# A change to a kernel

A Trainium2 kernel in raw Bass. Each change is traced through the code before it is run; then its result is given, and at the end why.

## The inputs

From the reference program:

~~~python
D_MODEL = 1024
BATCH = 1
SEQ = 256
DEPTH = 2
CHUNK = 64
N_HEADS = 8
N_KV_HEADS = 2
HEAD_DIM = 64
ATTN_WIDTH = N_HEADS * HEAD_DIM
ROPE_DIM = HEAD_DIM // 4
ROPE_THETA = 500000.0
N_IDX_HEADS = 4
IDX_DIM = 64
TOPK_MAX = 256
Q_BLOCK = 128
SGU_CHUNK = 128
SGU_GROUPS = 8
SGU_WIDTH = D_MODEL - ATTN_WIDTH
SGU_GROUP_DIM = SGU_WIDTH // SGU_GROUPS
D_FF = -(-(8 * D_MODEL) // (3 * 256)) * 256
PLE_DIM = 256
ALPHA = (2 * DEPTH) ** 0.25
BETA = (8 * DEPTH) ** -0.25
LN_EPS = 1e-5
Q_COLS = N_HEADS * HEAD_DIM
KV_COLS = N_KV_HEADS * HEAD_DIM
IQ_COLS = N_IDX_HEADS * IDX_DIM
IK_COLS = IDX_DIM
IW_COLS = N_IDX_HEADS
IN_SPLITS = (Q_COLS, KV_COLS, KV_COLS, IQ_COLS, IK_COLS, IW_COLS, SGU_WIDTH, SGU_WIDTH)
IN_COLS = Q_COLS + 2 * KV_COLS + IQ_COLS + IK_COLS + IW_COLS + 2 * SGU_WIDTH
ROPE_THETA_2 = 10000.0
NORM_EPS = 1e-6
NEG_INF = -1e30
D_FF_2 = 4 * D_MODEL
MAX_POS_OFFSET = 4096
MLA_HEADS = 8
MLA_Q_RANK = 384
MLA_KV_RANK = 256
MLA_NOPE = 64
MLA_ROPE = 32
def setup_inputs(seed=0):
    out = dict(first_inputs(seed))
    for name, value in second_inputs(seed + 1).items():
        if name != "x":
            out[name + "_2"] = value
    return out
def setup_inputs(seed=0):
    import zlib
    import numpy as np
    out = dict(_drawn_inputs(seed))
    spreads = {}
    factors = {'sgu_b': 8.0,
     'sgu_ln_g': 8.0,
     'sgu_ln_b': 8.0,
     'norm_mix_2': 3.071,
     'mla_q_lat_norm_2': 8.0,
     'mla_kv_lat_norm_2': 5.66,
     'mla_q_norm_2': 8.0,
     'mla_k_norm_2': 8.0,
     'dil_q_norm_2': 8.0,
     'dil_k_norm_2': 8.0,
     'diff_q_norm_2': 8.0,
     'diff_k_norm_2': 8.0,
     'diff_lambda_2': 8.0,
     'diff_subln_2': 5.016,
     'moba_q_norm_2': 8.0,
     'moba_k_norm_2': 8.0}
    for name, (base, spread) in spreads.items():
        noise = np.random.default_rng([zlib.crc32(name.encode()), seed]).standard_normal(out[name].shape)
        drawn = base * np.exp(spread * noise) if base else spread * noise
        out[name] = __import__('jax').numpy.asarray(drawn.astype(out[name].dtype))
    for name, factor in factors.items():
        out[name] = (out[name] * factor).astype(out[name].dtype)
    return out
~~~

## The kernel

This version passes the check below. Parts that the changes do not touch are left out, as marked.

~~~python
import math
from contextlib import ExitStack
import numpy as np
import concourse.bass as bass
from concourse import mybir
F32 = mybir.dt.float32
BF16 = mybir.dt.bfloat16
I32 = mybir.dt.int32
ALU = mybir.AluOpType
ACT = mybir.ActivationFunctionType
X_ = mybir.AxisListType.X
# ... lines 12 to 19 stand in the diff
LAM = 0.8 - 0.6 * math.exp(-0.3)
C_ID, C_CM, C_TRI, C_INV, C_HPI, C_MH, C_ONE, C_END = 0, 128, 256, 384, 424, 425, 426, 554
B_ID, B_TRI, B_UP, B_TRI4, B_M4, B_TRI16, B_M16 = range(7)
K_ADAB, K_NRM, K_C, K_SGB, K_END = 0, 96, 128, 136, 152
SMALL = [("mla_q_lat_norm_2", 384), ("mla_kv_lat_norm_2", 256), ("mla_q_norm_2", 96), ("mla_k_norm_2", 96),
         ("dil_q_norm_2", 64), ("dil_k_norm_2", 64), ("diff_q_norm_2", 64), ("diff_k_norm_2", 64),
         ("diff_subln_2", 128), ("moba_q_norm_2", 64), ("moba_k_norm_2", 64), ("diff_lambda_2", 256)]
NSMALL = sum(n for _, n in SMALL)
ADA = [(0, c) for c in (0, 1, 2, 3, 6, 7, 8, 9, 4, 5, 10, 11)] + [(1, c) for c in (0, 1, 2, 3, 6, 7, 8, 9, 4, 5, 10, 11)]
def plan():
# ... lines 30 to 33 left out
    def ada(i, *cs):
        for c in cs:
            out.append(("ada_w_2", i, (0, 1024), [(c * 512, c * 512 + 512)]))
    halves = ((0, 512), (512, 1024))
    for i in range(2):
# ... lines 39 to 42 left out
        for c in range(12):
            if c < 11:
                all_rows("w_ffn_in", i, 1024, [(c * 256, c * 256 + 256), (DFF + c * 256, DFF + c * 256 + 256)])
            if 1 <= c <= 8:
                ada(*ADA[i * 8 + c - 1])
            if c:
                out.append(("w_ffn_out", i, (c * 256 - 256, c * 256), [(0, 1024)]))
    for i in range(2):
# ... lines 51 to 63 left out
        for c in range(9):
            if c < 8:
                all_rows("mlp_w1_2", i, 1024, (c * 512, c * 512 + 512))
            if i == 0 and c < 8:
                ada(*ADA[16 + c])
# ... lines 69 to 71 left out
def pieces(k, w):
    per = SLOT // w
    kt = k // 128
    return [(a, min(per, kt - a)) for a in range(0, kt, per)]
def width(cols):
    return sum(b - a for a, b in cols)
def total():
    return sum((r1 - r0) * width(cols) for _, _, (r0, r1), cols in plan())
class Events:
# ... lines 81 to 84 left out
    def up(self, kind, *keys):
        return self._signal(kind, keys, 1)
    def landed(self, kind, *keys):
        return self._signal(kind, keys, 16)
    def _signal(self, kind, keys, by):
        if kind not in self.sems:
            self.sems[kind] = self.semaphore("s_" + kind)
        n = self.count[kind] = self.count.get(kind, 0) + by
        for key in keys:
            assert self.value.setdefault((kind, key), n) == n, (kind, key)
        return self.sems[kind], by
    def at(self, kind, key):
        if (kind, key) not in self.value:
            return self.sems.get(kind), 1
        return self.sems[kind], self.value[kind, key]
# ... lines 100 to 108 left out
    def up(self):
        self.n += 1
        return self.events.up(self.kind, self.n)
    def at(self):
        return self.events.at(self.kind, self.n)
class Waits:
    def __init__(self, eng):
        self.eng, self.past = eng, {}
    def wait_ge(self, sem, value):
        if self.past.get(id(sem), 0) < value:
            self.eng.wait_ge(sem, value)
            self.past[id(sem)] = value
def program(nc, W, xd, xTd, pTd, posd, pos2d, colvd, cstd, cstbd, vecd, sgwd, smalld, out):
    with ExitStack() as ctx:
        def sb(name, shape, dt=F32):
# ... lines 124 to 132 stand in the diff
        MIX = sb("MIX", [128, 2, 1024])
        H = sb("H", [128, 2, 3072])
        GB = sb("GB", [128, 2, 1024])
        VEC = sb("VEC", [128, 3072])
        VG = VEC[:, 0:2048].rearrange("p (a n) -> p a n", a=2)
        MV = VEC[:, 2048:3072].rearrange("p (t n) -> p t n", t=2)
        E = sb("E", [128, 2, 1024])
        PET = sb("PET", [128, 2, 768])
        SCR = sb("SCR", [128, 1024])
        SQ = sb("SQ", [128, 512])
        ACC = sb("ACC", [128, 2, 512])
        with nc.sbuf_tensor("TB", [128, 4, 2, 2, 64], F32) as TB:
            pass
        PTH = sb("PTH", [128, 2, 256], F32R)
        PTL = sb("PTL", [128, 2, 256], F32R)
        cst = sb("cst", [128, C_END])
        cstb = sb("cstb", [128, 7 * 128], BF16)
        selb = sb("selb", [128, 2, 256], BF16)
        small = sb("small", [128, NSMALL])
        colv = sb("colv", [128, K_END])
# ... lines 153 to 159 stand in the diff
        lam = sb("lam", [128, 2])
        with nc.sbuf_tensor("T", [128, 16, 256], F32) as T:
            pass
        HTH = sb("HTH", [128, 8, 256], F32R)
        HTL = sb("HTL", [128, 8, 256], F32R)
# ... lines 165 to 179 left out
        for nm, n in SMALL:
            at_ = sum(sm[k].shape[1] for k in sm)
# ... lines 182 to 185 left out
        def tok(t):
            return slice(t * 128, t * 128 + 128)
        def stationary(name, kt, t):
            if name == "x":
                return XTH[:, kt, tok(t)], XTL[:, kt, tok(t)]
            if name == "p":
                return PTH[:, kt, tok(t)], PTL[:, kt, tok(t)]
            return HTH[:, name + kt, tok(t)], HTL[:, name + kt, tok(t)]
        order = []
        def do(part, *args):
            order.append((part, args))
        free = [(b, []) for b in range(8)]
        def take():
            return free.pop(0)
        def give(b, *events):
            free.append((b, list(events)))
        chunks = plan()
        seq, later = [], []
        off = 0
        for n, (name, i, (r0, r1), cols) in enumerate(chunks):
            w = width(cols)
            for a, c in pieces(r1 - r0, w):
                it = dict(name=name, layer=i, chunk=n, a=a, n=c, w=w, off=off, col=cols[0][0])
                off += 128 * c * w
                if name == "ada_w_2":
                    later.append(it)
                else:
                    seq.append(it)
                    if later:
# ... lines 215 to 238 stand in the diff
                        cur["acc"] += 1
# ... lines 240 to 253 stand in the diff
                a, layer, c, n, _ = ada_done.pop(0)
                f = cur["sum"]
                cur["sum"] += 1
                b, fr = take()
                do("sum", f, a, layer, c, n, b, fr)
                mod_w.setdefault((layer, c // 2), []).append(("mod", f))
                acc_free[a] = [("sum", f)]
                give(b, ("mod", f))
        def chunk_items(name):
            while chunks[cur["chunk"]][0] == "ada_w_2":
                cur["chunk"] += 1
            assert chunks[cur["chunk"]][0] == name, (chunks[cur["chunk"]], name)
            its = [it for it in seq if it["chunk"] == cur["chunk"]]
            cur["chunk"] += 1
            return its
        def linear(name, lhs, after, evac, touter=False, mid=None, guard=None, pad=(0, 0)):
            its = chunk_items(name)
            w, kts = its[0]["w"], its[-1]["a"] + its[-1]["n"]
            g = uid()
            ps = [take(), None]
            def slot(it, t):
                b, fr = ps[t]
# ... lines 276 to 284 stand in the diff
                        while guard is not None and not guard():
                            yield
                        if mid:
                            mid()
                        ps[1] = take()
                    for it in its:
                        slot(it, t)
                        if t and it is its[0]:
                            advance(1)
                        if it is not its[-1]:
                            yield
                    evac(t, ps[t][0], ("mm", (g, t)))
                advance()
# ... lines 298 to 301 left out
            for it in its:
                advance()
                for t in range(2):
                    slot(it, t)
                if it is not its[-1]:
                    yield
            for t in range(2):
                evac(t, ps[t][0], ("mm", (g, t)))
            flush()
            yield
        def linear2(name, lhs, after, evacs, mid, pad=(0, 0)):
            ia, ib = chunk_items(name), chunk_items(name)
            assert len(ia) == 2 and len(ib) == 2
            advance()
            ps = [[take(), None], [take(), None]]
            gs = uid(), uid()
            def slot(it, c, t):
                b, fr = ps[c][t]
                its = (ia, ib)[c]
                do("mm", it, t, lhs, [(b, 0, it["w"], (gs[c], t) if it is its[-1] else None)], it is its[0],
                   it is its[-1], after[t] if it is its[0] else [], fr if it is its[0] else [],
                   pad[t] if it is ia[0] and c == 0 else 0)
            for t in range(2):
                if t:
                    ps[0][1], ps[1][1] = take(), take()
# ... lines 327 to 333 stand in the diff
                        mid()
                evacs[0](t, ps[0][t][0], ("mm", (gs[0], t)))
# ... lines 336 to 347 stand in the diff
            yield
        def run(gen):
            for _ in gen:
                pass
        def partial(name, parts, ps, first, last, evac=None):
            its = []
            for lhs, after in parts:
                its += [(it, lhs, after) for it in chunk_items(name)]
            g = uid()
            def one(n, t):
                it, lhs, after = its[n]
                end = last and n == len(its) - 1
# ... lines 360 to 373 stand in the diff
                        one(n, t)
                    evac(t, [("mm", (g, t, c)) for c in range(2)])
                advance()
            flush()
            return ("mm", its[-1][0]["id"])
        def alt():
            cur["turn"] += 1
            return "act" if cur["turn"] % 3 else "dve"
        def turn(srcs, after, dst, rows=128, pad=0):
            outs = []
            for a in range(0, len(srcs), 4):
                part = srcs[a:a + 4]
                b, fr = take()
                g, eng = uid(), alt()
                do("turn", g, part, dst(a, len(part)), rows, b, eng, after, fr, 0 if a else pad)
# ... lines 389 to 391 left out
        def turn_halves(srcs, after, dh, dl, t, pad=0):
            outs = []
            for a in range(0, len(srcs), 4):
                part = srcs[a:a + 4]
                b, fr = take()
                g, n = uid(), len(part)
                do("halves", g, part, dh[:, a:a + n, tok(t)], dl[:, a:a + n, tok(t)], b, after, fr, 0 if a else pad)
# ... lines 399 to 401 left out
        def to_XT(src, n, after, t, pad=0):
            return turn_halves([src[:, t, k * 128:k * 128 + 128] for k in range(n)], after, XTH, XTL, t, pad)
        def col(n):
            if cur["col"] + n > 256:
                cur["col"] = 0
            c = cur["col"]
# ... lines 408 to 414 stand in the diff
                yield
                if steps:
                    for f in steps.pop(0):
                        f()
                    yield
# ... lines 420 to 428 left out
        def attention(units, scale, filler=None, steps=1, pads=(), first=0):
            n = len(units)
            def scores(u, pad):
                u["id"] = uid()
# ... lines 433 to 445 left out
                nseg = sum(len(cols) for _, _, cols, _ in u["ps"])
                u["mx"] = col(nseg)
                if u["joint"]:
                    u["m1"] = col(1)
                    u["jsums"] = None
                u["nb"] = col(1 if u["joint"] else nseg)
                i = u["i"] = cur["buf"] % 2
                cur["buf"] += 1
                if u["joint"]:
                    u["jsums"] = col(nseg)
                u["e_free"] = e_free[i]
                do("soft", u)
                for k, (b, *_) in enumerate(u["ps"]):
                    give(b, ("exp", (u["id"], k)))
                u["x"] = ("exp", (u["id"], len(u["ps"]) - 1))
                if u["diff"]:
                    u["r4"], u["c2"] = col(4), col(2)
                    do("differ", u)
                    u["x"] = ("differ", u["id"])
            def turns(u, pad):
                i = u["i"]
                u["t"] = turn([E[:, i, c:c + 128] for c in u["blocks"]], [u["x"]] + p_free[i],
                              lambda a, c: PET[:, i, a * 128:(a + c) * 128].rearrange("p (n q) -> p n q", n=c), 128, pad)
                e_free[i] = [u["t"][-1]]
            def values(u):
# ... lines 471 to 473 left out
                ok["op"] = ("pv", u["id"])
# ... lines 475 to 478 left out
            for k in range(n + 2):
# ... lines 480 to 485 left out
                if filler is not None:
# ... lines 487 to 490 left out
        def normalised(ok, dst, sums, nh, dv):
            def done():
                g = uid()
                b = ok["bank"][0]
                do("normalise", g, b, dst, sums, col(nh), nh, dv, ok["op"])
# ... lines 496 to 501 stand in the diff
        advance()
        do("x0", 1)
        do("setup")
        vec_free = [[], [], []]
# ... lines 506 to 509 left out
        def ln_tile(key, t, after, between=None):
            sts, mv = col(12), col(2)
# ... lines 512 to 518 left out
        def norm_tile(t, after):
            g = uid()
            ss = col(1)
# ... lines 522 to 525 left out
        def norm_mod(layer, k, after):
            assert len(mod_w[(layer, 3 * k)]) == 2 and len(mod_w[(layer, 3 * k + 1)]) == 2
# ... lines 528 to 539 left out
        def turn_T(srcs, after, base, t, rows=128, pad=0):
            return turn(srcs, after, lambda a, c: T[0:rows, base + a:base + a + c, tok(t)], rows, pad)
        for i in range(2):
# ... lines 543 to 570 left out
            for t in range(2):
                do("rope_in", i, t, hw[t] + mix_free[t], list(scr["free"]))
                scr["free"] = [("kd", (i, t, 1))]
# ... lines 574 to 589 left out
            for rnd in range(8):
                mx8 = [col(8), col(8)]
# ... lines 592 to 597 left out
            scr["free"] = [("sel", (i, t)) for t in range(2)]
            run(fill)
            do("sgu_ln", i, gw, [col(1) for _ in range(2)], [col(1) for _ in range(2)], [col(1) for _ in range(2)],
               list(sq["free"]))
# ... lines 602 to 781 left out
        for i in range(2):
# ... lines 783 to 885 left out
            else:
                dw = [[[], []] for _ in range(6)]
                def part(cs_):
# ... lines 889 to 958 left out
            for t in range(2):
# ... lines 960 to 964 left out
                if i == 0:
                    for h in range(4):
                        segs = []
                        for gp in range(3):
# ... lines 969 to 973 left out
                            segs.append((T[bs:bs + 64, hd // 2, tok(t)], T[bs:bs + 64, 6 + hd // 2, 0:nk], nk, mk))
                        outs = [(h * 64, 64, [(gp * (t + 1) + kb, H[:, kb, 1536 + (gp * 4 + h) * 64:1600 + (gp * 4 + h) * 64])
                                              for gp in range(3) for kb in range(t + 1)])]
                        units.append(dict(banks=[segs[0:2], segs[2:3]], joint=True, diff=False, after=tw2, ok=ok,
                                          vafter=dw[2][0] + dw[2][1], sums=[SMd[t][:, h:h + 1]], outs=outs,
                                          blocks=[c * 128 for c in range(3 * (t + 1))]))
                else:
                    per = 4 // (t + 1)
                    for par in range(2):
                        hs = [par + 2 * j for j in range(4)]
                        for a in range(0, 4, per):
                            hh = hs[a:a + per]
                            segs = [(T[64 * par:64 * par + 64, 8 + h // 2, tok(t)],
# ... lines 987 to 990 left out
                            units.append(dict(banks=[segs], joint=False, diff=False, after=tw2, ok=ok,
# ... lines 992 to 1000 left out
            def put(t, b, done):
# ... lines 1002 to 1004 left out
                if t:
                    advance(1)
# ... lines 1007 to 1021 left out
            for c in range(9):
# ... lines 1023 to 1029 left out
                if c:
                    d = c - 1
                    los = []
                    for hf in range(2):
# ... lines 1034 to 1036 left out
                        do("ffn_turn", g, [GB[:, t, (d % 2) * 512 + (hf * 2 + kt) * 128:(d % 2) * 512 + (hf * 2 + kt) * 128 + 128]
                                           for kt in range(2) for t in range(2)], r2, b,
                           [("sq", (i, d, t)) for t in range(2)] + fr, ht_free[d % 2])
# ... lines 1040 to 1044 left out
                if c:
                    if acc4 is None:
# ... lines 1047 to 1051 left out
            if i == 0:
                mod, go = norm_mod(1, 0, [("tp", g), ("sq", (0, 7, 0)), ("sq", (0, 7, 1))])
            def last(t, done):
# ... lines 1055 to 1058 left out
                if t:
                    advance(1)
                if i == 0:
                    norm_tile(t, xg[t])
                else:
                    do("store", t, xg[t])
# ... lines 1065 to 1068 left out
        events = Events(sem)
        up, landed, at = events.up, events.landed, events.at
        def bc(src):
            return src.rearrange("(a n) -> a n", a=1).to_broadcast([128, src.shape[0]])
        def bank4(b, n=4, rows=128):
# ... lines 1074 to 1097 stand in the diff
            on = Waits(eng)
            own = Own(events, "pool_own")
            eng.dma_start(cst[:, :], cstd[:, :]).then_inc(*landed("cst", 0))
            eng.dma_start(posi[:, 0:2], posd).then_inc(*landed("pos", 0))
            eng.dma_start(posi[:, 2:4], pos2d).then_inc(*landed("pos2", 0))
            eng.dma_start(SCR[:, 0:896], cstbd[:, :]).then_inc(*landed("cstbf", 0))
            eng.dma_start(small[:, :], bc(smalld)).then_inc(*landed("small", 0))
            eng.dma_start(colv[:, :], colvd[:, :]).then_inc(*landed("colv", 0))
# ... lines 1106 to 1111 left out
            def load_vec(i, n, dst, r0, after):
                for e in after:
                    on.wait_ge(*at(*e))
                eng.dma_start(dst, bc(vecd[r0:r0 + 1024])).then_inc(*landed(f"vec{n % 3}", (i, n)))
            def load_sg(i, after):
                for e in after:
                    on.wait_ge(*at(*e))
                eng.dma_start(SGW, sgwd[i].rearrange("p (g t) -> p g t", g=8)).then_inc(*landed("sgw", i))
                eng.dma_start(PR, pTd[i].rearrange("p (k n) -> p k n", k=2)).then_inc(*landed("pT", i))
# ... lines 1121 to 1140 left out
            def tables(i, names, after):
                on.wait_ge(*at("trig", 0))
# ... lines 1143 to 1152 left out
            parts = dict(rsqrt=rsqrt, load_vec=load_vec, load_sg=load_sg, sgu_ln=sgu_ln, tables=tables)
            for part, args in order:
                if part in parts:
                    parts[part](*args)
        def tensor_program(eng):
# ... lines 1158 to 1162 left out
                    eng.matmul(banks[b][:, :], identb, cstb[:, 0:512], start=True, stop=True)
            def mm(it, t, lhs, outs, first, last, after, fr, pad):
                for e in fr:
                    on.wait_ge(*at(*e))
                busy(outs[0][0], pad)
# ... lines 1168 to 1175 stand in the diff
                        ps = banks[b][:, 0:cw]
                        eng.matmul(ps, xh, hi[:, j, c0:c0 + cw], start=first and j == 0, stop=False)
                        eng.matmul(ps, xh, lo[:, j, c0:c0 + cw], start=False, stop=False)
                        op = eng.matmul(ps, xl, hi[:, j, c0:c0 + cw], start=False, stop=last and j == n - 1)
                    keys = ([key] if key else []) + ([it["id"]] if t and o == len(outs) - 1 else [])
                    if keys:
                        op.then_inc(*up("mm", *keys))
            def total(f, a, layer, c, n, b, after):
# ... lines 1184 to 1186 left out
                on.wait_ge(*at("ada", (n, 3)))
# ... lines 1188 to 1190 left out
                op.then_inc(*up("sum", f))
            def turn(g, srcs, dst, rows, b, by, after, fr, pad):
# ... lines 1193 to 1201 left out
            def halves(g, srcs, dh, dl, b, after, fr, pad):
                turn(g, srcs, None, 128, b, None, after, fr, pad)
            def ffn_turn(g, srcs, r2, b, after, _):
                turn(g, srcs, None, 128, b, None, after, [], 0)
            def modulate(g, layer, k, t, a, HM, b, fr, after, _, __, pad):
                turn(g, [MIX[:, t, (a + j) * 128:(a + j) * 128 + 128] for j in range(4)], None, 128, b, None,
                     after[:-1], fr, pad)
            def sel_score(i, t, par, b, after, fr, _, pad):
# ... lines 1210 to 1215 left out
                for n_, h in enumerate((par, par + 2)):
                    op = eng.matmul(banks[b][:, n_ * nk:n_ * nk + nk], T[64 * par:64 * par + 64, 6 + h // 2, tok(t)],
# ... lines 1218 to 1228 left out
            def gain(g, layer, k, hf, buf, b, _, fr, __):
# ... lines 1230 to 1233 left out
                eng.matmul(banks[b][:, :], ones, buf, start=True, stop=True).then_inc(*up("gain_mm", g))
            def scores(u):
                for k, (b, fr, cols, segs) in enumerate(u["ps"]):
# ... lines 1237 to 1248 left out
                    op.then_inc(*up("score", (u["id"], k)))
            def values(u, b, fr):
# ... lines 1251 to 1260 left out
                op.then_inc(*up("pv", u["id"]))
            parts = dict(mm=mm, sum=total, turn=turn, halves=halves, ffn_turn=ffn_turn, modulate=modulate,
                         sel_score=sel_score, gating=gating, gain=gain, scores=scores, values=values)
            for part, args in order:
                if part in parts:
                    parts[part](*args)
        def scalar_program(eng):
            on = Waits(eng)
# ... lines 1269 to 1280 stand in the diff
            def setup():
                on.wait_ge(*at("colv", 0))
                act(cond, cond, ACT.Silu).then_inc(*up("cond", 0))
                on.wait_ge(*at("rr", 0))
                act(SIN[:, :, :], trig[:, 2, :, :], ACT.Sin)
                on.wait_ge(*at("ab", 0))
                act(COS[:, :, :], trig[:, 3, :, :], ACT.Sin, bias=cst[:, C_HPI:C_HPI + 1], scale=-1.0
                    ).then_inc(*up("trig", 0))
            def turn(g, srcs, dst, rows, b, by, _, __, ___):
                if by == "act":
                    on.wait_ge(*at("tp", g))
                    act(dst, bank4(b, len(srcs), rows), ACT.Copy).then_inc(*up("turn_act", g))
            def halves(g, srcs, dh, dl, b, _, __, ___):
                on.wait_ge(*at("tp", g))
                act(dh, bank4(b, len(srcs)), ACT.Copy).then_inc(*up("th", g))
            def ffn_turn(g, srcs, r2, b, _, after):
# ... lines 1297 to 1299 left out
                act(HTH[:, r2:r2 + 2, :], banks[b][:, :].rearrange("p (n q) -> p n q", n=2), ACT.Copy
                    ).then_inc(*up("th", g))
            def modulate(g, layer, k, t, a, HM, b, _, after, shifted, also, __):
                if a == 0:
# ... lines 1304 to 1307 left out
                    for kt in range(4):
                        op = act(HM[:, kt, tok(t)], banks[b][:, kt * 128:kt * 128 + 128], ACT.Identity,
# ... lines 1310 to 1315 left out
                act(XTH[:, a:a + 4, tok(t)], HM[:, a:a + 4, tok(t)], ACT.Copy).then_inc(*up("th", g))
            def hin(key, dst, b, w, done, after=()):
# ... lines 1318 to 1320 left out
                act(dst, banks[b][:, 0:w], ACT.Copy).then_inc(*up("hin", key))
            def lat(key, dst, b, w, after):
                for e in after:
                    on.wait_ge(*at(*e))
                act(dst, banks[b][:, 0:w], ACT.Copy).then_inc(*up("lat", key))
# ... lines 1326 to 1335 left out
            def sgu_ln(i, gw, mean, ss, nb, after):
                for e in after:
                    on.wait_ge(*at(*e))
                for t in range(2):
# ... lines 1340 to 1343 left out
                    act(SQ[:, 0:512], GB[:, t, 512:1024], ACT.Copy, accum_out=mean[t]).then_inc(*up("ln_sum", (i, t)))
                for t in range(2):
# ... lines 1346 to 1350 left out
                    act(SQ[:, 0:512], GB[:, t, 512:1024], ACT.Square, bias=mean[t], accum_out=ss[t]
# ... lines 1352 to 1356 left out
            def p_split(i, after):
# ... lines 1358 to 1360 left out
                act(PTH[:, :, :], PR, ACT.Copy).then_inc(*up("ph", i))
            def soft(u):
                i, n = u["i"], u["id"]
# ... lines 1364 to 1375 left out
            def ple(key, t, c, b, after):
                for e in after:
                    on.wait_ge(*at(*e))
                act(GB[:, t, c * 512:c * 512 + 512], banks[b][:, :], ACT.Copy).then_inc(*up("ple", key))
# ... lines 1380 to 1388 left out
            def relu2(key, t, c, b, done, after):
# ... lines 1390 to 1395 left out
                act(fs, fs, ACT.Square).then_inc(*up("sq", key))
            def norm_sq(g, t, ss, after):
                for e in after:
                    on.wait_ge(*at(*e))
                act(MIX[:, t, :], X[:, t, :], ACT.Square, accum_out=ss).then_inc(*up("norm_sq", g))
# ... lines 1401 to 1407 left out
            def mla_k(t, b, done, after):
# ... lines 1409 to 1412 left out
                act(k3[:, :, 0:64], banks[b][:, :].rearrange("p (h d) -> p h d", h=8), ACT.Copy).then_inc(*up("mla_k", t))
# ... lines 1414 to 1417 left out
            def gain(g, layer, k, hf, buf, b, _, __, after):
# ... lines 1419 to 1421 left out
                act(VG[:, k, hf * 512:hf * 512 + 512], banks[b][:, :], ACT.Copy).then_inc(*up("gain", g))
            def diff_out(t, b, r, op, after):
                on.wait_ge(*at(*op))
                act(MIX[:, t, 0:512], banks[b][:, :], ACT.Copy).then_inc(*up("diff_cp", t))
# ... lines 1426 to 1429 left out
            parts = dict(split=split, x0=x0, setup=setup, turn=turn, halves=halves, ffn_turn=ffn_turn,
                         modulate=modulate, hin=hin, lat=lat, gelu=gelu, sel_score=sel_score, sgu_ln=sgu_ln,
                         p_split=p_split, soft=soft, ple=ple, gate=gate, ffn=ffn, relu2=relu2, norm_sq=norm_sq,
                         lambdas=lambdas, lat_sq=lat_sq, mla_k=mla_k, qk_sq=qk_sq, gain=gain, diff_out=diff_out)
            for part, args in order:
                if part in parts:
                    parts[part](*args)
        def vector_program(eng):
# ... lines 1438 to 1447 stand in the diff
                                  ).then_inc(*up("xl0", t))
            def setup():
                on.wait_ge(*at("cstbf", 0))
                eng.tensor_copy(cstb[:, :], SCR[:, 0:896]).then_inc(*up("cstb", 0))
                on.wait_ge(*at("pos", 0))
# ... lines 1453 to 1456 left out
                ang, kk, rr, ab = (trig[:, n, :, :] for n in range(4))
# ... lines 1458 to 1479 left out
                                         ).then_inc(*own.up())
                on.wait_ge(*own.at())
                eng.tensor_scalar(rr, rr, PI, -PI, ALU.min, ALU.max).then_inc(*up("rr", 0))
                on.wait_ge(*at("rr", 0))
                eng.scalar_tensor_tensor(out=ab, in0=rr, scalar=-1.0, in1=rr, op0=ALU.mult, op1=ALU.max
# ... lines 1485 to 1492 stand in the diff
                for j in range(4):
                    kt = it["a"] + j
                    if kt == 0:
                        op = eng.tensor_scalar(ACC[:, a, :], view[:, j, :], cond[:, kt:kt + 1], None, ALU.mult)
                    else:
                        on.wait_ge(*at("ada", (n, j - 1) if j else it["prev"]))
                        op = eng.scalar_tensor_tensor(out=ACC[:, a, :], in0=view[:, j, :], scalar=cond[:, kt:kt + 1],
                                                      in1=ACC[:, a, :], op0=ALU.mult, op1=ALU.add)
                    op.then_inc(*up("ada", (n, j)))
            def total(f, a, layer, c, n, b, _):
                on.wait_ge(*at("colv", 0))
                on.wait_ge(*at("sum", f))
# ... lines 1505 to 1507 left out
            def turn(g, srcs, dst, rows, b, by, _, __, ___):
# ... lines 1509 to 1511 left out
            def halves(g, srcs, dh, dl, b, _, __, ___):
                on.wait_ge(*at("th", g))
                eng.tensor_tensor(dl, bank4(b, len(srcs)), dh.bitcast(F32), ALU.subtract).then_inc(*up("tl", g))
            def ffn_turn(g, srcs, r2, b, _, __):
                on.wait_ge(*at("th", g))
                eng.tensor_tensor(HTL[:, r2:r2 + 2, :], banks[b][:, :].rearrange("p (n q) -> p n q", n=2),
                                  HTH[:, r2:r2 + 2, :].bitcast(F32), ALU.subtract).then_inc(*up("tl", g))
# ... lines 1519 to 1526 left out
            def modulate(g, layer, k, t, a, HM, b, _, after, shifted, also, __):
                if a:
# ... lines 1529 to 1532 left out
                    for j in range(4):
                        kt = a + j
                        op = eng.tensor_scalar(HM[:, kt, tok(t)], banks[b][:, j * 128:j * 128 + 128],
# ... lines 1536 to 1539 left out
                eng.tensor_tensor(XTL[:, a:a + 4, tok(t)], HM[:, a:a + 4, tok(t)], XTH[:, a:a + 4, tok(t)].bitcast(F32),
                                  ALU.subtract).then_inc(*up("tl", g))
            def rope(x4, cos, sin, nh, hf):
# ... lines 1543 to 1545 left out
                assert n <= 512
# ... lines 1547 to 1551 left out
                eng.tensor_tensor(x4[:, :, 0, :], P4[:, :, 0, :], Q4[:, :, 1, :], ALU.subtract)
# ... lines 1553 to 1555 left out
            def rope_in(i, t, after, free_):
                on.wait_ge(*at("trig", 0))
# ... lines 1558 to 1609 left out
            def p_split(i, _):
                on.wait_ge(*at("ph", i))
                eng.tensor_tensor(PTL[:, :, :], PR, PTH[:, :, :].bitcast(F32), ALU.subtract).then_inc(*up("pl", i))
            def soft(u):
                k = 0
                for q, (b, _, cols, _) in enumerate(u["ps"]):
                    nk = cols[0][1]
                    on.wait_ge(*at("score", (u["id"], q)))
# ... lines 1618 to 1627 left out
                eng.tensor_scalar(u["nb"], mx, -u["scale"], None, ALU.mult).then_inc(*up("nb", u["id"]))
                if u["joint"]:
                    on.wait_ge(*at("exp", (u["id"], len(u["ps"]) - 1)))
                    eng.tensor_reduce(u["sums"][0], u["jsums"], X_, ALU.add).then_inc(*own.up())
            def differ(u):
                i, nk, r4, c2 = u["i"], u["nk"], u["r4"], u["c2"]
                on.wait_ge(*at("exp", (u["id"], 1)))
# ... lines 1635 to 1647 left out
                op.then_inc(*up("differ", u["id"]))
# ... lines 1649 to 1693 left out
            def norm_apply(g, t, ss):
                on.wait_ge(*at("rsqrt", ("nt", g)))
                eng.tensor_scalar(MIX[:, t, :], X[:, t, :], ss, None, ALU.mult).then_inc(*up("hn", g))
# ... lines 1697 to 1716 left out
            def lambdas(lt, after):
# ... lines 1718 to 1726 left out
                eng.tensor_tensor(lam[:, 0:1], lt[:, 0:1], lt[:, 1:2], ALU.subtract).then_inc(*own.up())
# ... lines 1728 to 1744 left out
            def qk_rope(key, x, nh, hd, hf, r0, cos, sin, w, r, free_):
# ... lines 1746 to 1756 left out
                on.wait_ge(*at("trig", 0))
# ... lines 1758 to 1790 left out
            parts = dict(split=split, x0=x0, setup=setup, ada=ada, sum=total, turn=turn, halves=halves,
# ... lines 1792 to 1837 left out
def kernel(**inputs):
# ... lines 1839 to 1841 left out
    parts = []
# ... lines 1843 to 1871 left out
    args = [nc.dram_tensor(n, x_.shape, mybir.dt.from_np(x_.dtype), kind="ExternalInput").ap()
            for n, x_ in arrays.items()]
    args.append(nc.dram_tensor("out", (1, S, D), F32, kind="ExternalOutput").ap())
# ... lines 1875 to 1877 left out
~~~

## The check

Each version is built for the chip and then run in the instruction-level simulator with its race detector on. The run must end, and the outputs must be finite and agree with the reference within bounds. A version can fail by a data race, a semaphore race, a deadlock, NaN or inf, wrong values, a read of memory that it has not written, or a refusal by the build. The simulator fills memory that was never written with NaN and refuses most reads of bytes that still belong to an earlier tile.

## Change 1, to the kernel above

~~~diff
--- before.py
+++ after.py
@@ -12,8 +12,7 @@
 F32R = mybir.dt.float32r
 S, D = 256, 1024
 SLOT = 2048
-NRAW = 3
-NPAIR = 3
+NBUF = 9
 DFF = 2816
 ALPHA = 4 ** 0.25
 BIG = 1e30
@@ -124,9 +123,9 @@
             return ctx.enter_context(nc.sbuf_tensor(name, shape, dt))
         def sem(name):
             return ctx.enter_context(nc.semaphore(name))
-        RAW = sb("RAW", [128, NRAW, SLOT])
-        WH = sb("WH", [128, NPAIR, SLOT], F32R)
-        WL = sb("WL", [128, NPAIR, SLOT], F32R)
+        with nc.sbuf_tensor("RAW", [128, NBUF, SLOT], F32) as RAW:
+            pass
+        WB = sb("WB", [128, NBUF, SLOT], F32R)
         X = sb("X", [128, 2, 1024])
         XTH = sb("XTH", [128, 8, 256], F32R)
         XTL = sb("XTL", [128, 8, 256], F32R)
@@ -153,7 +152,7 @@
         modc = sb("modc", [128, 2, 48])
         posi = sb("posi", [128, 4], I32)
         posf = sb("posf", [128, 4])
-        trig = sb("trig", [128, 4, 2, 40])
+        trig = SQ[:, 0:320].rearrange("p (n t f) -> p n t f", n=4, t=2)
         COS = sb("COS", [128, 2, 40])
         SIN = sb("SIN", [128, 2, 40])
         st = sb("st", [128, 256])
@@ -215,24 +214,34 @@
                         seq.append(later.pop(0))
         for n, it in enumerate(seq):
             it["id"] = n
-            it["freed"] = ("ada", (n, 3)) if it["name"] == "ada_w_2" else ("wl", n)
-        cur = {"chunk": 0, "item": 0, "made": 0, "used": 0, "acc": 0, "sum": 0, "id": 0, "col": 0, "turn": 0, "buf": 0,
+        cur = {"chunk": 0, "item": 0, "load": 0, "ahead": 0, "pairs": 3, "acc": 0, "sum": 0, "id": 0, "col": 0, "turn": 0, "buf": 0,
                "ada": None}
-        pair_user = [None] * NPAIR
+        bufs = [(n, []) for n in range(NBUF)]
         acc_free = [[], []]
         ada_done = []
         mod_w = {}
         def uid():
             cur["id"] += 1
             return cur["id"]
-        def advance(most=NPAIR):
-            while cur["item"] < len(seq) and most:
+        def loads(most=NBUF):
+            while cur["load"] < len(seq) and most:
+                if not bufs or (len(bufs) == 1 and cur["load"] > cur["item"]):
+                    return
+                it = seq[cur["load"]]
+                it["raw"], after = bufs.pop(0)
+                do("load", it, after)
+                cur["load"] += 1
+                most -= 1
+        def advance(most=NBUF):
+            loads()
+            while cur["item"] < cur["load"] and most:
                 it = seq[cur["item"]]
                 if it["name"] == "ada_w_2":
                     a = it["acc"] = cur["acc"] % 2
                     it["prev"] = cur["ada"]
                     cur["ada"] = (it["id"], 3)
                     do("ada", it, [] if it["a"] else acc_free[a])
+                    bufs.append((it["raw"], [("ada", (it["id"], 3))]))
                     if it["a"]:
                         acc_free[a] = None
                         ada_done.append((a, it["layer"], it["col"] // 512, it["id"], cur["chunk"]))
@@ -240,14 +249,19 @@
                         if cur["acc"] >= 2 and acc_free[cur["acc"] % 2] is None:
                             flush(0, 1)
                 else:
-                    if cur["made"] - cur["used"] >= NPAIR:
+                    if cur["ahead"] >= cur["pairs"] or not bufs:
                         return
                     most -= 1
-                    p = it["pair"] = cur["made"] % NPAIR
-                    cur["made"] += 1
-                    do("split", it, pair_user[p])
-                    pair_user[p] = it["id"]
+                    cur["ahead"] += 1
+                    it["high"], after = bufs.pop(0)
+                    do("split", it, after)
                 cur["item"] += 1
+                loads()
+        def used(it):
+            cur["ahead"] -= 1
+            for b in (it["high"], it["raw"]):
+                bufs.append((b, [("mm", it["id"])]))
+            loads()
         def flush(age=1, most=9):
             while most and ada_done and cur["chunk"] >= ada_done[0][4] + age:
                 most -= 1
@@ -276,9 +290,9 @@
                 do("mm", it, t, lhs, [(b, 0, w, (g, t) if it is its[-1] else None)], it is its[0], it is its[-1],
                    after[t] if it is its[0] else [], fr if it is its[0] else [], pad[t] if it is its[0] else 0)
                 if t:
-                    cur["used"] += 1
+                    used(it)
             if touter:
-                assert len(its) <= NPAIR
+                assert len(its) <= cur["pairs"]
                 advance()
                 for t in range(2):
                     if t:
@@ -327,7 +341,7 @@
                 for it in ia:
                     slot(it, 0, t)
                     if t:
-                        cur["used"] += 1
+                        used(it)
                         if it is ia[0]:
                             advance(1)
                     elif it is ia[0]:
@@ -336,12 +350,12 @@
                 if t:
                     advance(1)
                 slot(ib[0], 1, t)
-            cur["used"] += 1
+            used(ib[0])
             yield
             advance()
             for t in range(2):
                 slot(ib[1], 1, t)
-            cur["used"] += 1
+            used(ib[1])
             for t in range(2):
                 evacs[1](t, ps[1][t][0], ("mm", (gs[1], t)))
             flush()
@@ -360,14 +374,14 @@
                 do("mm", it, t, lhs, [(ps[t][c][0], c * 512, 512, (g, t, c) if end else None) for c in range(2)],
                    first and n == 0, end, after, ps[t][0][1] + ps[t][1][1] if first and n == 0 else [], 0)
                 if t:
-                    cur["used"] += 1
+                    used(it)
             if evac is None:
                 for n in range(len(its)):
                     advance()
                     one(n, 0)
                     one(n, 1)
             else:
-                assert len(its) <= NPAIR
+                assert len(its) <= cur["pairs"]
                 advance()
                 for t in range(2):
                     for n in range(len(its)):
@@ -408,7 +422,7 @@
             cur["col"] += n
             return st[:, c:c + n]
         scr = {"free": [("cstb", 0)]}
-        sq = {"free": []}
+        sq = {"free": [("trig", 0)]}
         def weave(gen, steps):
             steps = list(steps)
             for _ in gen:
@@ -496,6 +510,8 @@
                 give(b, ("norm", g))
                 ok["out"] = ("norm", g)
             return dict(n=nh, done=done)
+        loads(3)
+        do("load_x")
         advance(1)
         xt_w = [[("xl0", t)] for t in range(2)]
         do("x0", 0)
@@ -1074,24 +1090,22 @@
             return banks[b][0:rows, 0:128 * n].rearrange("p (n q) -> p n q", n=n)
         def sync_program(eng):
             on = Waits(eng)
-            def load(n):
-                it = seq[n]
+            def load(it, after):
                 w = it["n"] * it["w"]
-                if n >= NRAW:
-                    on.wait_ge(*at(*seq[n - NRAW]["freed"]))
-                eng.dma_start(RAW[:, n % NRAW, 0:w], W[it["off"]:it["off"] + 128 * w].rearrange("(p w) -> p w", p=128)
-                              ).then_inc(*landed(f"raw{n % NRAW}", n))
-            for n in range(NRAW):
-                load(n)
-            eng.dma_start(X[:, :, :], xd[0].rearrange("(t p) d -> p t d", p=128)).then_inc(*landed("x", 0))
-            for n in range(NRAW, len(seq)):
-                load(n)
+                for e in after:
+                    on.wait_ge(*at(*e))
+                eng.dma_start(RAW[:, it["raw"], 0:w], W[it["off"]:it["off"] + 128 * w].rearrange("(p w) -> p w", p=128)
+                              ).then_inc(*landed(f"raw{it['raw']}", it["id"]))
+            def load_x():
+                eng.dma_start(X[:, :, :], xd[0].rearrange("(t p) d -> p t d", p=128)).then_inc(*landed("x", 0))
+            def store(t, after):
+                for e in after:
+                    on.wait_ge(*at(*e))
+                eng.dma_start(out[0, tok(t), :], X[:, t, :]).then_inc(*landed(f"out{t}", 0))
+            parts = dict(load=load, load_x=load_x, store=store)
             for part, args in order:
-                if part == "store":
-                    t, after = args
-                    for e in after:
-                        on.wait_ge(*at(*e))
-                    eng.dma_start(out[0, tok(t), :], X[:, t, :]).then_inc(*landed(f"out{t}", 0))
+                if part in parts:
+                    parts[part](*args)
             for t in range(2):
                 on.wait_ge(*at(f"out{t}", 0))
         def gpsimd_program(eng):
@@ -1168,8 +1182,8 @@
                 for e in after:
                     on.wait_ge(*at(*e))
                 on.wait_ge(*at("wl", it["id"]))
-                p, w, n = it["pair"], it["w"], it["n"]
-                hi, lo = (b[:, p, 0:n * w].rearrange("p (k w) -> p k w", k=n) for b in (WH, WL))
+                w, n = it["w"], it["n"]
+                hi, lo = (WB[:, p, 0:n * w].rearrange("p (k w) -> p k w", k=n) for p in (it["high"], it["raw"]))
                 for o, (b, c0, cw, key) in enumerate(outs):
                     for j in range(n):
                         xh, xl = stationary(lhs, it["a"] + j, t)
@@ -1269,12 +1283,12 @@
             def act(dst, src, f, **k):
                 return eng.activation(dst, src, f, **k)
             eng.dma_start(GBT, xTd.rearrange("p (k n) -> p k n", k=8)).then_inc(*landed("xT", 0))
-            def split(it, user):
-                n, p, w = it["id"], it["pair"], it["n"] * it["w"]
-                on.wait_ge(*at(f"raw{n % NRAW}", n))
-                if user is not None:
-                    on.wait_ge(*at("mm", user))
-                act(WH[:, p, 0:w], RAW[:, n % NRAW, 0:w], ACT.Copy).then_inc(*up("wh", n))
+            def split(it, after):
+                n, w = it["id"], it["n"] * it["w"]
+                on.wait_ge(*at(f"raw{it['raw']}", n))
+                for e in after:
+                    on.wait_ge(*at(*e))
+                act(WB[:, it["high"], 0:w], RAW[:, it["raw"], 0:w], ACT.Copy).then_inc(*up("wh", n))
             def x0(t):
                 on.wait_ge(*at("xT", 0))
                 act(XTH[:, :, tok(t)], GBT[:, :, tok(t)], ACT.Copy).then_inc(*up("xh0", t))
@@ -1438,10 +1452,10 @@
             on = Waits(eng)
             own = Own(events, "dve_own")
             def split(it, _):
-                n, p, w = it["id"], it["pair"], it["n"] * it["w"]
+                n, w = it["id"], it["n"] * it["w"]
                 on.wait_ge(*at("wh", n))
-                eng.tensor_tensor(WL[:, p, 0:w], RAW[:, n % NRAW, 0:w], WH[:, p, 0:w].bitcast(F32), ALU.subtract
-                                  ).then_inc(*up("wl", n))
+                eng.tensor_tensor(WB[:, it["raw"], 0:w], RAW[:, it["raw"], 0:w], WB[:, it["high"], 0:w].bitcast(F32),
+                                  ALU.subtract).then_inc(*up("wl", n))
             def x0(t):
                 on.wait_ge(*at("xh0", t))
                 eng.tensor_tensor(XTL[:, :, tok(t)], GBT[:, :, tok(t)], XTH[:, :, tok(t)].bitcast(F32), ALU.subtract
@@ -1485,8 +1499,8 @@
                                          ).then_inc(*up("ab", 0))
             def ada(it, after):
                 n, a = it["id"], it["acc"]
-                view = RAW[:, n % NRAW, :].rearrange("p (k w) -> p k w", k=4)
-                on.wait_ge(*at(f"raw{n % NRAW}", n))
+                view = RAW[:, it["raw"], :].rearrange("p (k w) -> p k w", k=4)
+                on.wait_ge(*at(f"raw{it['raw']}", n))
                 on.wait_ge(*at("cond", 0))
                 for e in after:
                     on.wait_ge(*at(*e))
~~~

### Trace

**1. The hunks, in order.**
- Constants: `NRAW`, `NPAIR` give way to `NBUF = 9`.
- SBUF: RAW (3), WH (3), WL (3) become one F32R tensor WB of nine 8 KiB slots, with RAW as an F32 name over the same bytes. `trig` becomes a view of SQ columns 0..319.
- Planner: `bufs`, `loads`, a new `advance` and `used(it)` replace `made`/`used`/`pair_user`.
- Callers: `linear`, `linear2` and `partial` call `used(it)`. The asserts compare with `cur["pairs"]`, which is 3.
- `sq["free"]` starts with `("trig", 0)`. `loads(3)` and `load_x` stand before the first `advance(1)`.
- Sync: `load`, `load_x` and `store` run from `order`; semaphores are raw0..raw8.
- Tensor `mm`, scalar `split`, vector `split` and `ada` index WB or RAW by `it["high"]` and `it["raw"]`.

**2. Space and aliasing.** Before: 3 × 3 × 8 KiB = 72 KiB. After: 9 × 8 KiB = 72 KiB, and `trig` gives back 1280 bytes. `with nc.sbuf_tensor("RAW", ...) as RAW: pass` releases the range, and WB of equal size is allocated next. The shapes match, so slot n of RAW is slot n of WB.

**3. In-place low half.** Does `eng.tensor_tensor(WB[:, it["raw"], 0:w], RAW[:, it["raw"], 0:w], WB[:, it["high"], 0:w].bitcast(F32), ALU.subtract)` damage its input? Output and in0 have identical addresses and order, and fp32 `tensor_tensor` has no two-port mode (the Trainium skill, VectorE page), so each element is read before it is written. The scalar read of RAW is finished at `wh`, which the vector engine waits on. Both inputs start at partition 0.

**4. Reuse of a slot.** After the matmuls, `used` frees both slots with `("mm", it["id"])`. That increment is on the last matmul of t=1. `mm` waits for `wl`, `wl` follows `wh`, and `wh` follows the landing. Matmuls complete in program order (the Trainium skill, TensorE page). A load into either slot waits for this mm value, so all earlier readers and writers are done. An ada slot is freed by `("ada", (id, 3))`; its four vector steps are chained. Each rawN semaphore has one DMA in flight, because the next load to that slot is behind the consumer of the former one.

**5. `trig` in SQ.** The setup writes it, ACT reads it for SIN and COS, and `("trig", 0)` is signalled by the last read. `sgu_ln` takes `list(sq["free"])`, so it waits. Other first users of SQ have lines left out. Nothing printed breaks it.

**6. Can the planner really have three splits ahead?** Let A be items split and not used, L items loaded and not split, F free slots: 2A + L + F = 9.
- `loads(3)`: A=0, L=3, F=6.
- `advance(1)` first calls `loads()` with most=9. It stops only at `len(bufs) == 1 and cur["load"] > cur["item"]`: five more loads, L=8, F=1.
- Split of item 0: `it["high"], after = bufs.pop(0)` gives A=1, L=7, F=0. The `loads()` after it does nothing.
- A further `advance()` with a weight item next: `cur["ahead"] >= cur["pairs"] or not bufs` is true by `not bufs`. It returns with A=1, not 3.

**7. A middle trip without ada items.** `used(it)`: A=0, F=2; its `loads()` takes one: L=8, F=1. The next `advance()` splits one: A=1, L=7, F=0. The state repeats, so A never exceeds 1. Non-touter `linear` and `partial` with `evac is None` survive, since each calls `advance()`, does both token tiles of one item, then `used`.

**8. Do ada items mend this?** An ada item appends its raw slot: L falls by one, F becomes 1, and `loads()` stops at one free slot. A following weight item can then split. Alternating ada and weight items raise A to 3, and later one-for-one use can hold it: at A=3, F=0, `used` gives A=2, F=2, then one load leaves F=1, and `advance` returns to A=3. So the trouble lies at least before the first ada item. `ADA` has 24 entries; the printed plan places 16 with `ada(*ADA[i * 8 + c - 1])` in the ffn loop from c=1, and 8 with `ADA[16 + c]` in the second model. That accounts for all. Hence everything of layer 0 before its ffn is a stretch without ada, with A at most 1.

**9. What needs more than one split?** `linear2` runs t=0 over both items of `ia` and then `slot(ib[0], 1, t)`, before any `used`. It needs three. `touter` `linear` and `partial` with `evac` need all their items, guarded only by `len(its) <= cur["pairs"]`, which compares with the constant 3 and not with the splits made. Take `linear2` at A=0, L=8, F=1:
- `advance()` splits ia[0] only.
- Tensor queue: mm(ia[0], t=0), mm(ia[1], t=0), mm(ib[0], t=0), mm(ia[0], t=1), ...
- mm(ia[1], t=0) has `on.wait_ge(*at("wl", it["id"]))`.
- The split of ia[1] enters `order` only at `advance(1)` after `used(ia[0])`. Its `after` is whatever slot reaches the front of `bufs`. With F=0 before `used`, the list holds ia[0]'s high and raw slots, both tagged `("mm", ia[0])`.
- That event is signalled by mm(ia[0], t=1), which stands behind mm(ia[1], t=0) in the tensor queue.
The tensor engine waits for wl(ia[1]), the scalar engine's split of ia[1] needs mm(ia[0], t=1), and each needs the other. The cycle does not depend on timing. The same cycle arises for a touter `linear` of two or more items.

**10. Is such a call met in that stretch?** The call sites and plan lines 39 to 42 are left out. The mixing part of layer 0 must end in a 1024 by 1024 output projection, which has the two-chunk, two-items-each shape that `linear2` asserts. With w=512, `pieces` gives 2048/512 = 4 k-tiles per item, hence two items per chunk. That makes the call likely there, though not printed. The old planner kept separate rings for raw and pairs, so its `advance` always reached three.

**11. Remaining places.** `load_x` stands after three loads, as before. `store` entries are at the end of `order`, behind all loads on sync. Loads blocked in order wait only for earlier mm or ada events.

**12. Weighing.** Aliasing, in-place subtraction and slot reuse are ordered. The planner spends its slots on read-ahead and keeps only one for high halves, while t-outer code assumes up to three splits. The forecast is a certain cycle at the first t-outer multi-item product in the ada-free start; the doubt is only whether the hidden calls place one there.

Verdict before the run: it deadlocks (chance of passing: 15 in 100).

### Result

The version deadlocked.

~~~text
DeadlockException: Deadlock detected!
simulate(): machine quiescent with 46 timeline(s) still parked — deadlock:
  core 0 I-2549: parked on SemWait { wait: SyncWait { sync_type: semaphore, id: 131, ant_name: Some("s_wh"), wait_mode: sem_ge_imm, wait_value: Some(2), wait_reg: None }, receive_overhead_ns: 7 }
  core 0 I-4994: parked on SemWait { wait: SyncWait { sync_type: semaphore, id: 160, ant_name: Some("s_wl"), wait_mode: sem_ge_imm, wait_value: Some(2), wait_reg: None }, receive_overhead_ns: 29 }
[cut]
~~~

## Trying a fix

Steps 6 and 9 found this fault. The `s_wh` wait for 2 is the vector engine's and the `s_wl` wait for 2 likely `mm`'s: the second split never ran. The message is cut after two of 46 timelines. `loads` must reserve a slot for every split still allowed.

~~~diff
--- before.py
+++ after.py
@@ -226,5 +226,5 @@
         def loads(most=NBUF):
             while cur["load"] < len(seq) and most:
-                if not bufs or (len(bufs) == 1 and cur["load"] > cur["item"]):
+                if len(bufs) <= cur["pairs"] - cur["ahead"]:
                     return
                 it = seq[cur["load"]]
~~~

The start becomes six loaded and three free; three splits give A=3, L=3, F=0. Each split, `used` and ada item keeps F at least 3 - A, and with L=0 a load is always allowed, so `advance` can reach three. SBUF and semaphore counts stay unchanged. The remaining risk is a race that the deadlock hid, chiefly an unprinted early user of SQ while `trig` is live. Slot reuse is ordered, so passing is likely. Chance of passing: 82 in 100.

The patched version passed the check.

The pass confirms that `advance` can now make three splits and that no fault hid behind the deadlock in the simulator; the patched version was not run on a chip. The patch cures the fault. It gives up some read-ahead: six raw items at the start instead of eight. The aliasing and slot-reuse hunks were not tested alone.

## Why change 1 failed

The deciding rule comes from the code: a matmul queued before the first `used` needs its split made without any slot that this `used` or a later one frees. Before the change, separate rings for raw items and pairs protected these lines. Matmuls complete in program order (the Trainium skill, TensorE page) and the scalar queue is FIFO, so a chip would hang too (not run).

The trace in hindsight. The forecast was right. Steps 6, 7 and 9 decided it, and they hold: one split ahead (2·1 + 7 + 0 = 9, recounted). Step 10 rested on left-out lines, guessing at the output projection. The result settles the doubt of step 12, whether such a call stands in the ada-free stretch, but the message does not name the call. The wait value 2 places the stall at the second weight item of the whole order, so it came in the first products, whose lines are left out, and not at the output projection at which step 10 guessed. The patched version's pass fits the conclusions of steps 2 to 5, in the simulator only.

To carry over. When separate buffer rings are merged into one pool, count the slots that read-ahead can hold and check that the remainder still covers every item a consumer needs before its first release. An assert against a constant such as `cur["pairs"]` does not show that so many were made.
